# A change to a kernel

A Trainium2 kernel in Tile. Each change is traced through the code before it is run; then its result is given, and at the end why.

## The reference

~~~python
import math
import jax, jax.numpy as jnp
from jax import lax
import numpy as np
D_MODEL = 1024
BATCH = 1
SEQ = 1024
DEPTH = 1
CHUNK = 64
HEAD_DIM = 64
POOL_WINDOWS = (2, 4, 8, 16)
POOL_WIDTH = D_MODEL // 4
POOL_GROUP = POOL_WIDTH // len(POOL_WINDOWS)
DSA_WIDTH = 3 * D_MODEL // 8
DSA_HEADS = DSA_WIDTH // HEAD_DIM
FOX_WIDTH = 3 * D_MODEL // 8
FOX_HEADS = FOX_WIDTH // HEAD_DIM
MIX_WIDTH = POOL_WIDTH + DSA_WIDTH + FOX_WIDTH
IDX_HEADS = 8
IDX_DIM = 32
DSA_TOPK_MAX = 256
DSA_QBLOCK = 32
FOX_QBLOCK = 128
RMS_EPS = 1e-6
IN_SIZES = (
    POOL_WIDTH, POOL_WIDTH,
    DSA_WIDTH, DSA_WIDTH, DSA_WIDTH, DSA_WIDTH,
    IDX_HEADS * IDX_DIM, IDX_DIM, IDX_HEADS,
    FOX_WIDTH, FOX_WIDTH, FOX_WIDTH, FOX_WIDTH,
    FOX_HEADS,
)
IN_COLS = 2 * POOL_WIDTH + 4 * DSA_WIDTH + IDX_HEADS * IDX_DIM + IDX_DIM + IDX_HEADS + 4 * FOX_WIDTH + FOX_HEADS
kernel_name = 'hybrid_pool_dsa_fox_chunk_causal'
def rmsnorm(x, g):
    xf = x.astype(jnp.float32)
    y = xf * lax.rsqrt(jnp.mean(xf * xf, axis=-1, keepdims=True) + RMS_EPS)
    return (y * g.astype(jnp.float32)).astype(x.dtype)
def split_columns(z):
    parts = []
    off = 0
    for n in IN_SIZES:
        parts.append(z[..., off:off + n])
        off += n
    return parts
def pool_mixer(v, w_grp, scale):
    B, L, _ = v.shape
    vf = v.astype(jnp.float32)
    cs = jnp.pad(jnp.cumsum(vf, axis=1), ((0, 0), (1, 0), (0, 0)))
    t = jnp.arange(L)
    outs = []
    for gi, w in enumerate(POOL_WINDOWS):
        sl = slice(gi * POOL_GROUP, (gi + 1) * POOL_GROUP)
        c = cs[:, :, sl]
        lo = jnp.maximum(t + 1 - w, 0)
        win_sum = c[:, t + 1] - c[:, lo]
        cnt = (t + 1 - lo).astype(jnp.float32)[None, :, None]
        outs.append(win_sum / cnt - vf[:, :, sl])
    p = jnp.stack(outs, axis=2).astype(v.dtype)
    y = jnp.einsum('blgc,gcd->blgd', p, w_grp).reshape(B, L, POOL_WIDTH)
    return y * scale
def dsa_mixer(q, k, v, iq, ik, iw, topk):
    B, L, H, dh = q.shape
    n_blocks = L // DSA_QBLOCK
    key_pos = jnp.arange(L)
    sm_scale = 1.0 / math.sqrt(dh)
    gather = jax.vmap(lambda arr, idx: arr[idx])
    def block(bi):
        start = bi * DSA_QBLOCK
        qb = lax.dynamic_slice_in_dim(q, start, DSA_QBLOCK, axis=1)
        iqb = lax.dynamic_slice_in_dim(iq, start, DSA_QBLOCK, axis=1)
        iwb = lax.dynamic_slice_in_dim(iw, start, DSA_QBLOCK, axis=1)
        qpos = start + jnp.arange(DSA_QBLOCK)
        limit = (qpos // CHUNK + 1) * CHUNK
        dots = jnp.einsum('bqhd,bsd->bqhs', iqb, ik).astype(jnp.float32)
        score = jnp.einsum('bqh,bqhs->bqs', iwb.astype(jnp.float32), jax.nn.relu(dots))
        admissible = key_pos[None, None, :] < limit[None, :, None]
        score = jnp.where(admissible, score, -jnp.inf)
        _, sel = lax.top_k(score, topk)
        valid = sel < limit[None, :, None]
        kg = gather(k, sel)
        vg = gather(v, sel)
        s = jnp.einsum('bqhd,bqkhd->bqhk', qb, kg).astype(jnp.float32) * sm_scale
        s = jnp.where(valid[:, :, None, :], s, -jnp.inf)
        p = jax.nn.softmax(s, axis=-1).astype(v.dtype)
        return jnp.einsum('bqhk,bqkhd->bqhd', p, vg)
    o = lax.map(block, jnp.arange(n_blocks))
    return jnp.transpose(o, (1, 0, 2, 3, 4)).reshape(B, L, H, dh)
def fox_mixer(q, k, v, log_f):
    B, L, H, dh = q.shape
    sm_scale = 1.0 / math.sqrt(dh)
    F = jnp.transpose(jnp.cumsum(log_f, axis=1), (0, 2, 1))
    outs = []
    for bi in range(L // FOX_QBLOCK):
        s0 = bi * FOX_QBLOCK
        e = s0 + FOX_QBLOCK
        s = jnp.einsum('bqhd,bkhd->bhqk', q[:, s0:e], k[:, :e]).astype(jnp.float32) * sm_scale
        s = s + F[:, :, s0:e, None] - F[:, :, None, :e]
        mask = jnp.arange(s0, e)[:, None] >= jnp.arange(e)[None, :]
        s = jnp.where(mask[None, None], s, -jnp.inf)
        p = jax.nn.softmax(s, axis=-1).astype(v.dtype)
        outs.append(jnp.einsum('bhqk,bkhd->bqhd', p, v[:, :e]))
    return jnp.concatenate(outs, axis=1)
def setup_inputs(seed: int = 0) -> dict:
    key = jax.random.key(seed)
    ks = jax.random.split(key, 9)
    x = jax.random.normal(ks[0], (BATCH, SEQ, D_MODEL), jnp.float32)
    w_in = jax.random.normal(ks[1], (DEPTH, D_MODEL, IN_COLS), jnp.float32) * D_MODEL ** -0.5
    norm_g = 1.0 + 0.02 * jax.random.normal(ks[2], (DEPTH, D_MODEL), jnp.float32)
    pool_w = jax.random.normal(ks[3], (DEPTH, len(POOL_WINDOWS), POOL_GROUP, POOL_GROUP), jnp.float32) * POOL_GROUP ** -0.5
    pool_scale = 1.0 + 0.1 * jax.random.normal(ks[4], (DEPTH, POOL_WIDTH), jnp.float32)
    fox_bf = 3.0 + 0.5 * jax.random.normal(ks[5], (DEPTH, FOX_HEADS), jnp.float32)
    w_out = jax.random.normal(ks[6], (DEPTH, MIX_WIDTH, D_MODEL), jnp.float32) * MIX_WIDTH ** -0.5
    final_g = 1.0 + 0.02 * jax.random.normal(ks[7], (D_MODEL,), jnp.float32)
    return {'x': x, 'w_in': w_in, 'norm_g': norm_g, 'pool_w': pool_w, 'pool_scale': pool_scale,
            'fox_bf': fox_bf, 'w_out': w_out, 'final_g': final_g}
def reference(x, w_in, norm_g, pool_w, pool_scale, fox_bf, w_out, final_g):
    B, L, _ = x.shape
    topk = min(DSA_TOPK_MAX, L // 4)
    idx_w_scale = IDX_HEADS ** -0.5
    for layer in range(DEPTH):
        h = rmsnorm(x, norm_g[layer])
        z = jnp.einsum('bld,dc->blc', h, w_in[layer])
        (pv, pg, dq, dk, dv, dg, iq, ik, iw, fq, fk, fv, fg, ff) = split_columns(z)
        a_out = pool_mixer(pv, pool_w[layer], pool_scale[layer]) * jax.nn.silu(pg)
        b_o = dsa_mixer(dq.reshape(B, L, DSA_HEADS, HEAD_DIM), dk.reshape(B, L, DSA_HEADS, HEAD_DIM),
                        dv.reshape(B, L, DSA_HEADS, HEAD_DIM), iq.reshape(B, L, IDX_HEADS, IDX_DIM),
                        ik, iw * idx_w_scale, topk)
        b_out = b_o.reshape(B, L, DSA_WIDTH) * jax.nn.silu(dg)
        log_f = jax.nn.log_sigmoid(ff.astype(jnp.float32) + fox_bf[layer].astype(jnp.float32))
        c_o = fox_mixer(fq.reshape(B, L, FOX_HEADS, HEAD_DIM), fk.reshape(B, L, FOX_HEADS, HEAD_DIM),
                        fv.reshape(B, L, FOX_HEADS, HEAD_DIM), log_f)
        c_out = c_o.reshape(B, L, FOX_WIDTH) * jax.nn.silu(fg)
        mixed = jnp.concatenate([a_out, b_out, c_out], axis=-1)
        x = x + jnp.einsum('blc,cd->bld', mixed, w_out[layer])
    return rmsnorm(x, final_g)
_drawn_inputs = setup_inputs
def setup_inputs(seed=0):
    import zlib
    import numpy as np
    out = dict(_drawn_inputs(seed))
    spreads = {}
    factors = {'norm_g': 5.933, 'fox_bf': 4.402, 'final_g': 2.861}
    for name, (base, spread) in spreads.items():
        noise = np.random.default_rng([zlib.crc32(name.encode()), seed]).standard_normal(out[name].shape)
        drawn = base * np.exp(spread * noise) if base else spread * noise
        out[name] = __import__('jax').numpy.asarray(drawn.astype(out[name].dtype))
    for name, factor in factors.items():
        out[name] = (out[name] * factor).astype(out[name].dtype)
    return out
~~~

## The kernel

This version passes the check below. Parts that the changes do not touch are left out, as marked.

~~~python
from contextlib import ExitStack
import concourse.bass as bass
import concourse.tile as tile
from concourse import mybir
from concourse._compat import with_exitstack
import concourse._compat as _compat
def _warn_once_fixed(msg, *args, **kwargs):
    kwargs.pop("level", None)
_compat.warn_once_per_call_stack = _warn_once_fixed
_compat.log.warn_once_per_call_stack = _warn_once_fixed
F32 = mybir.dt.float32
F32R = mybir.dt.float32r
BF = mybir.dt.bfloat16
I32 = mybir.dt.int32
AF = mybir.ActivationFunctionType
OP = mybir.AluOpType
AX = mybir.AxisListType
PSUM = bass.MemoryType.PSUM
DRAM = bass.MemoryType.DRAM
D = 1024
L = 1024
KT = 8
NT = 8
NH = 6
TOPK = 256
EPS = 1e-6
NEG = -1e30
LOW = -3.4028234663852886e38
(PV, PG, DQ, DK, DV, DG, IQ, IK, IW, FQ, FK, FV, FG, FF) = (
    0, 256, 512, 896, 1280, 1664, 2048, 2304, 2336, 2344, 2728, 3112, 3496, 3880)
PE, ACT, DVE, POOL, SP = "PE", "ACT", "DVE", "POOL", "SP"
def f32(ap):
    return ap.bitcast(F32)
class Buf:
    def __init__(self, tag, shape, dt, idx):
        self.tag, self.shape, self.dt, self.idx = tag, shape, dt, idx
        self.ap = None
        self.left = 0
        self.end = 0.0
        self.slot = None
    def __call__(self):
        return self.ap
class Slot:
    def __init__(self, space, off, size):
        self.space, self.off, self.size = space, off, size
        self.free = 0.0
        self.cur = None
        self.over = []
class Tag:
    def __init__(self, name, phase):
        self.name, self.phase = name, phase
        self.slots = []
        self.made = 0
        self.given = 0
        self.low = 0
        self.out = set()
class Op:
    __slots__ = ("eng", "fn", "dur", "pr", "seq", "deps", "bufs", "outs", "end", "left", "bytes", "lag", "tr", "lock")
class Plan:
    SLACK = 0.3
    LAT = {PE: 0.25, ACT: 0.2, DVE: 0.2, POOL: 0.2, SP: 0.1}
    def __init__(self):
        self.tags, self.ops, self.bufs = {}, [], []
        self.last_w, self.readers = {}, {}
        self.seq = 0
        self.spaces = {}
    def tag(self, name, space, size, offs, phase=0):
        t = self.tags.setdefault(name, Tag(name, phase))
        for o in offs:
            t.slots.append(Slot(space, o, size))
    def link(self):
        every = [(t, s) for t in self.tags.values() for s in t.slots]
        for t, s in every:
            s.over = [(t2, s2) for t2, s2 in every if s2 is not s and s2.space == s.space
                      and s2.off < s.off + s.size and s.off < s2.off + s2.size]
    def new(self, tag, shape, dt=F32):
        t = self.tags[tag]
        b = Buf(t, shape, dt, t.made)
        t.made += 1
        return b
    def op(self, eng, fn, dur, r=(), w=(), pr=0.0, nbytes=0, lag=0.0, tr=False, lock=False):
        o = Op()
        o.eng, o.fn, o.dur, o.pr, o.seq, o.bytes, o.lag = eng, fn, dur, pr, self.seq, nbytes, lag
# ... lines 84 to 117 left out
        best, at = None, 0.0
# ... lines 119 to 236 left out
    def emit(self, order):
        for o in order:
            for b in o.bufs:
                if b.ap is None:
                    self.place(b)
            o.fn()
def t_act(n, psum=False, acc=False):
    return (0.052 if psum else 0.094) + n / 1200.0 + (0.193 if acc else 0.0)
def t_dve(n, two=False, acc=False, fast=1):
    return (0.13 if two else 0.07) + n / 960.0 / fast + (0.065 if acc else 0.0) + 0.002
def t_pool(n):
    return 0.1 + n * 2.1 / 960.0
def t_mm(n):
    return 0.0675 if n < 0 else max(n * 0.41667e-3 + 0.0135, 0.107)
@with_exitstack
def tile_trunk(ctx: ExitStack, tc: tile.TileContext, x, w_in, norm_g, pool_w, pool_scale,
# ... lines 253 to 258 left out
    P = Plan()
    KB = 1024
    def lay(space, base, items, phase=0):
        for name, size, n in items:
            P.tag(name, space, size, [base + size * q for q in range(n)], phase)
            base += size * n
        return base
# ... lines 266 to 272 left out
    NC_ = 672
# ... lines 274 to 287 left out
    lay("F", f1 + 9 * KB + 4160, [("pq", 4160, 2), ("pw", KB, 1)], 1)
    lay("F", f1, [("mask", 9 * KB, 1)], 2)
    f3 = lay("F", f1 + 9 * KB, [("P", 2 * KB, 12), ("nf", 4 * KB, 2), ("ot", 2 * KB, 2), ("gt", 2 * KB, 2),
                                ("rx", 2 * KB, 2)], 2)
# ... lines 292 to 303 left out
    FSZ, RSZ = max(f2, f3) + 4160, r3
    P.tag("pv", "F", 4160, [FSZ - 4160, f1 + 9 * KB], 1)
    sb = ctx.enter_context(tc.tile_pool(name="sb", bufs=1))
    pp = ctx.enter_context(tc.tile_pool(name="pp", bufs=1, space=PSUM))
    scr = ctx.enter_context(tc.tile_pool(name="scr", bufs=1, space=DRAM))
    FA = sb.tile([128, FSZ // 4], F32, name="FA")
    RA = sb.tile([128, RSZ // 4], F32R, name="RA")
    P.spaces["F"], P.spaces["R"] = FA, RA
    P.spaces["PS"] = [pp.tile([128, 512], F32, name=f"bank{i}") for i in range(8)]
    def dram(name, shape, dt=F32):
        return scr.tile(shape, dt, name=name)
    def ld(dst, src, nbytes, r=(), w=(), pr=0.0):
        def fn():
            o, i = dst(), src()
            if o.dtype == F32R:
                o = f32(o)
            if i.dtype == F32R:
                i = f32(i)
            nc.sync.dma_start(o, i)
        P.op(SP, fn, 0.6, r, w, pr, nbytes)
    A = lambda fn, n, r, w, pr=0.0, psum=False, acc=False: P.op(ACT, fn, t_act(n, psum, acc), r, w, pr)
    V = lambda fn, n, r, w, pr=0.0, two=False, acc=False, fast=1, lock=None: P.op(
        DVE, fn, t_dve(n, two, acc, fast), r, w, pr, lock=(two or fast > 1) if lock is None else lock)
    G = lambda fn, n, r, w, pr=0.0: P.op(POOL, fn, t_pool(n), r, w, pr, lock=n > 4)
    M = lambda fn, n, r, w, pr=0.0: P.op(PE, fn, t_mm(n), r, w, pr, tr=n < 0)
    PR_NORM, PR_EV, PR_PJ = 0.0, -10.0, 10.0
    PR_DOT, PR_SEL, PR_W, PR_AT = 1.0, 5.0, 1.5, 2.0
    cc = P.new("c", [128, NC_])
    cpos = [0]
    def carve(n, dt=F32):
        w = n if dt != BF else n // 2
        o = cpos[0]
        cpos[0] += w
        assert cpos[0] <= NC_
        k = (cc, "c", o)
        def ap():
            a = cc()[:, o:o + w]
            return a if dt == F32 else a.bitcast(dt)
        return ap, k
    ident, k_ident = carve(128)
    iot, k_iot = carve(128)
    identb, k_identb = carve(128, BF)
    cmask, k_cmask = carve(128)
    half, k_half = carve(1)
    bfb, k_bfb = carve(NH)
    lom, k_lom = carve(1)
    for r, c in ((0, 0.0), (32, -1.0), (64, 0.0), (96, -1.0)):
        G(lambda r=r, c=c: nc.gpsimd.memset(lom()[r:r + 32], c), 1, [], [k_lom])
    xt0 = P.new("xt", [128, D])
    for u in range(2):
        ld(lambda u=u: xt0()[:, u * 512:u * 512 + 512], lambda u=u: x[0:128, u * 512:u * 512 + 512], 262144,
           w=[(xt0, u)], pr=-100)
    G(lambda: nc.gpsimd.iota(iot(), pattern=[[1, 128]], base=0, channel_multiplier=-1,
                             allow_small_or_imprecise_dtypes=True), 128, [], [k_iot])
    V(lambda: nc.vector.tensor_scalar(ident(), iot(), 0.0, None, op0=OP.is_equal), 128, [k_iot], [k_ident], -50)
# ... lines 359 to 365 left out
    ld(lambda: grow()[:, :D], lambda: norm_g[0:1, :], 4096, w=[(grow, 0)], pr=-101)
    G(lambda: nc.gpsimd.memset(grow()[:, D:], 1.0), 60, [], [(grow, 1)], -99)
    for u in range(2):
        P.op(PE, lambda u=u: nc.tensor.matmul(gb[u](), grow()[:, D:], grow()[:, u * 512:u * 512 + 512], start=True,
                                              stop=True), 1.7, [(grow, 0), (grow, 1)], [gb[u]], -99)
    ld(bfb, lambda: bass.AP(tensor=fox_bf.tensor, offset=fox_bf.offset, ap=[[0, 128], [1, NH]]), 3000, w=[k_bfb],
       pr=50)
    G(lambda: nc.gpsimd.memset(half(), -0.5), 1, [], [k_half])
    V(lambda: nc.vector.tensor_scalar(cmask(), iot(), 0.0, NEG, op0=OP.is_gt, op1=OP.mult), 128, [k_iot], [k_cmask],
      20)
    hT = [P.new("hT", [128, 2, KT, 512], F32R) for _ in range(2)]
    def hs(i):
        return hT[i // 4], slice(i % 4 * 128, i % 4 * 128 + 128)
    def split_w(Wh, Wl, src, c0, n, kw, kh, eng=POOL, pr=PR_W, rt="raw"):
        raw = P.new(rt, [128, 4, n])
        s = slice(4 * kh, 4 * kh + 4)
        kk = (kw, "w", kh, c0)
        ld(raw, lambda: src[kh * 512:kh * 512 + 512, c0:c0 + n].rearrange("(k p) c -> p k c", p=128), 512 * n * 4,
           w=[raw], pr=pr)
        A(lambda: nc.scalar.activation(Wh()[:, s, :], raw(), AF.Copy), 4 * n, [raw], [kk + ("h",)], pr)
        P.op(eng, lambda: (nc.gpsimd if eng == POOL else nc.vector).tensor_tensor(
            Wl()[:, s, :], raw(), f32(Wh()[:, s, :]), op=OP.subtract),
            t_pool(4 * n) if eng == POOL else t_dve(4 * n, True), [raw, kk + ("h",)], [kk + ("l",)], pr)
    def wkeys(kw, kh, cols):
        return [(kw, "w", kh, c, t) for c in cols for t in "hl"]
    def chunk(cols, pr=PR_W, engs=None, rts=None):
        W = P.new("Wt", [128, 2, KT, 384], F32R)
# ... lines 393 to 403 left out
    def mm3(p, n, a_h, a_l, b_h, b_l, keys, pr, first, last):
        def one(fa, fb, st, sp):
            M(lambda: nc.tensor.matmul(p()[:, :n], fa(), fb(), start=st, stop=sp), n, keys, [p], pr)
        one(a_h, b_h, first, False)
        one(a_h, b_l, False, False)
        one(a_l, b_h, False, last)
    def tokproj(i, W, pr):
        Wt, n, starts = W
        p = P.new("pj", [128, 512])
        H, t = hs(i)
        for k in range(KT):
            mm3(p, n, lambda k=k: H()[:, 0, k, t], lambda k=k: H()[:, 1, k, t],
                lambda k=k: Wt()[:, 0, k, :n], lambda k=k: Wt()[:, 1, k, :n],
                [(H, i, k // 4, "h"), (H, i, k // 4, "l")] + wkeys(Wt, k // 4, starts), pr, k == 0, k == KT - 1)
        return p
    def rstd(ss, k_ss, pr, more=0):
# ... lines 420 to 423 left out
        for e in range(1, more + 1):
            V(lambda e=e: nc.vector.scalar_tensor_tensor(v(), ss()[:, e:e + 1], 1.0 / D, v(), op0=OP.mult, op1=OP.add),
              1, [k_ss[e], (b, 0)], [(b, 0)], pr, two=True)
        P.op(POOL, lambda: nc.gpsimd.tensor_tensor(r0(), v(), half(), op=OP.pow), 0.5, [(b, 0), k_half], [(b, 1)], pr)
        V(lambda: nc.vector.tensor_scalar(a(), v(), -0.5, None, op0=OP.mult), 1, [(b, 0)], [(b, 2)], pr)
        V(lambda: nc.vector.tensor_scalar(a(), a(), r0(), r0(), op0=OP.mult, op1=OP.mult), 1, [(b, 1), (b, 2)],
# ... lines 430 to 433 left out
    def norm(i):
        pr = PR_NORM + i * 0.01
# ... lines 436 to 456 left out
        for u in range(2):
# ... lines 458 to 465 left out
            V(lambda p=p, u=u, hh=hh, H=H, t=t: nc.vector.tensor_tensor(
                H()[:, 1, 4 * u:4 * u + 4, t], p(), f32(hh()), op=OP.subtract),
              512, [p, (H, i, u, "h")], [(H, i, u, "l")], pr)
    KI = P.new("KI", [128, L], F32R)
    FFA, k_FFA = carve(NT * NH)
    SC = {i: P.new(f"sc{i}", [128, (i + 1) * 128]) for i in range(2, NT)}
    iwb, _ = carve(NT * 8)
    Z = {}
    def idx_proj(i, W):
        pr = PR_NORM + i * 0.01 + 0.005
        p = tokproj(i, W, pr)
        zo = 0 if i > 1 else 256
        z = P.new("z", [128, 302]) if i > 1 else P.new("zs", [128, 46])
        Z[i] = z
        A(lambda: nc.scalar.activation(z(), p()[:, zo:302], AF.Copy), 302 - zo, [p], [z], pr, psum=True)
        G(lambda: nc.gpsimd.tensor_tensor(FFA()[:, i * NH:i * NH + NH], z()[:, 296 - zo:302 - zo], bfb(), op=OP.add), 6,
          [z, k_bfb], [(cc, "ff", i)], pr + 0.5)
        G(lambda: nc.gpsimd.tensor_scalar(iwb()[:, 8 * i:8 * i + 8], z()[:, 288 - zo:296 - zo], 8.0 ** -0.5, None,
                                          op0=OP.mult), 8, [z], [(cc, "iw", i)], pr + 0.5)
    def rep(i, h0, n, pr):
        zt = P.new("zt", [128, 1, 128])
        z0 = 0 if i > 1 else 8
        G(lambda: nc.gpsimd.tensor_copy(
            zt()[:, :n, :].rearrange("p h (a b) -> p h a b", b=32),
            Z[i]()[:, 32 * (h0 - z0):32 * (h0 - z0 + n)].rearrange("p (h b) -> p h b", b=32)[:, :, None, :]
            .to_broadcast([128, n, 4, 32])), 61 * n, [Z[i]], [zt], pr)
        return zt
    def idx_k(i):
        pr = PR_NORM + i * 0.01 + 0.006
        zt = rep(i, 8, 1, pr)
        pk = P.new("pn", [128, 512])
        M(lambda: nc.tensor.transpose(pk()[:, :128], zt()[:, 0, :], ident()), -128, [zt, k_ident], [pk], pr)
        kk = lambda: KI()[:, i * 128:i * 128 + 128]
        A(lambda: nc.scalar.activation(kk(), pk()[:, :128], AF.Copy), 128, [pk], [(KI, i)], pr, psum=True)
        V(lambda: nc.vector.scalar_tensor_tensor(kk(), f32(kk()), lom(), pk()[:, :128], op0=OP.mult, op1=OP.add), 128,
          [pk, (KI, i), k_lom], [(KI, i)], pr)
    def idx_tile(i):
        pr = PR_DOT + i * 0.01
        QI = P.new("QI", [128, 8, 128], F32R)
# ... lines 505 to 509 left out
        A(lambda: nc.scalar.activation(qn()[:, 0], pq(), AF.Copy), 256, [pq], [(qn, 0)], pr, psum=True)
        V(lambda: nc.vector.tensor_tensor(qn()[:, 1], pq(), f32(qn()[:, 0]), op=OP.subtract), 256, [pq, (qn, 0)],
          [(qn, 1)], pr)
        d = dram(f"qi{i}", [2, 2, 128, 128])
# ... lines 514 to 520 left out
        for c in range(0, n, 512):
# ... lines 522 to 524 left out
            for h in range(8):
# ... lines 526 to 533 left out
                if h == 0:
                    V(lambda rl=rl, w=w, acc=acc, wc=wc: nc.vector.tensor_scalar(acc(), rl()[:, :w], wc(), None,
                                                                                 op0=OP.mult), w,
                      [rl, (cc, "iw", i)], [ka], pr, two=True, fast=2)
                else:
                    V(lambda rl=rl, w=w, acc=acc, wc=wc: nc.vector.scalar_tensor_tensor(
                        acc(), rl()[:, :w], wc(), acc(), op0=OP.mult, op1=OP.add), w, [rl, (cc, "iw", i), ka], [ka],
                      pr, two=True)
        G(lambda: nc.gpsimd.memset(SC[i]()[0:64, n - 64:n], LOW), 32,
          [], [(SC[i], c) for c in range(0, n, 512)], pr)
    def sck(i):
        return [(SC[i], c) for c in range(0, (i + 1) * 128, 512)]
    nf_d = dram("nf_d", [NH, L])
    def forget():
        pr = PR_DOT
        N = NT * NH
# ... lines 550 to 584 left out
    def vtile(p, Vb, pr):
        pv = lambda: p()[:, :384].rearrange("p (a b c) -> p a b c", b=2, c=64)
        vv = lambda: Vb().rearrange("p (a b c) -> p a b c", b=4, c=64)
        A(lambda: nc.scalar.activation(vv()[:, :, 0:4:3, :], pv(), AF.Copy), 384, [p], [(Vb, "h")], pr, psum=True)
        V(lambda: nc.vector.tensor_tensor(vv()[:, :, 1:3, :], pv(), f32(vv()[:, :, 0:4:3, :]), op=OP.subtract), 384,
          [p, (Vb, "h")], [(Vb, "l")], pr)
    def fvproj(i, W):
        p = tokproj(i, W, PR_PJ)
        Vf[i] = P.new("V", [128, NH * 128], F32R)
        vtile(p, Vf[i], PR_EV)
    vd_d = [dram(f"vd{i}", [128, NH * 128]) for i in range(NT)]
    def dvproj(i, W):
        p = tokproj(i, W, PR_PJ)
        t = P.new("Vt", [128, NH * 128], F32R)
        vtile(p, t, PR_EV)
        ld(lambda: vd_d[i], t, 393216, r=[(t, "h"), (t, "l")], w=[("vd", i)], pr=PR_EV)
    def load_vd(i):
        Vd[i] = P.new("V", [128, NH * 128], F32R)
        ld(Vd[i], lambda: vd_d[i], 393216, r=[("vd", i)], w=[(Vd[i], "h"), (Vd[i], "l")], pr=PR_AT)
    def chan_w(col):
        Wh = P.new("Wh", [128, KT, 128], F32R)
        Wl = P.new("Wl", [128, KT, 128], F32R)
        for kh in range(2):
            raw = P.new("raw", [128, 4, 128])
            s = slice(4 * kh, 4 * kh + 4)
            ld(raw, lambda kh=kh: w_in[kh * 512:kh * 512 + 512, col:col + 128].rearrange("(k p) c -> p k c", p=128),
               262144, w=[raw], pr=PR_W)
            A(lambda raw=raw, s=s: nc.scalar.activation(Wh()[:, s, :], raw(), AF.Copy), 512, [raw], [(Wh, kh)], PR_W)
            G(lambda raw=raw, s=s: nc.gpsimd.tensor_tensor(Wl()[:, s, :], raw(), f32(Wh()[:, s, :]), op=OP.subtract),
              512, [raw, (Wh, kh)], [(Wl, kh)], PR_W)
        return Wh, Wl
    def chan_mm(W, u, then, pr=PR_PJ):
        Wh, Wl = W
        p = P.new("pj", [128, 512])
        H = hT[u]
        for k in range(KT):
            hk = [(H, i, k // 4, c) for i in range(4 * u, 4 * u + 4) for c in "hl"]
            kw = [(Wh, k // 4), (Wl, k // 4)]
            mm3(p, 512, lambda k=k: Wh()[:, k, :], lambda k=k: Wl()[:, k, :],
                lambda k=k: H()[:, 0, k, :], lambda k=k: H()[:, 1, k, :], hk + kw, pr, k == 0, k == KT - 1)
        then(u, p)
    def chan(*parts):
        W = [chan_w(col) for col, _ in parts]
        for u in range(2):
            for w, (_, then) in zip(W, parts):
                chan_mm(w, u, then)
    QKD = {}
    def qkproj(kind, col, pair, scale):
        def then(u, p):
            hl = P.new("n", [128, 2, 512], F32R)
            A(lambda: nc.scalar.activation(hl()[:, 0], p(), AF.Copy, scale=scale), 512, [p], [(hl, 0)], PR_EV, psum=True)
            V(lambda: nc.vector.scalar_tensor_tensor(hl()[:, 1], p(), scale, f32(hl()[:, 0]), op0=OP.mult,
                                                     op1=OP.subtract), 512, [p, (hl, 0)], [(hl, 1)], PR_EV)
            d = dram(f"qk_{kind}{pair}{u}", [2, 128, 512])
            QKD[kind, pair, u] = d
            ld(lambda: d.rearrange("l p c -> p l c"), hl, 524288, r=[(hl, 0), (hl, 1)], w=[("qk", kind, pair, u)],
               pr=PR_EV)
        return col + pair * 128, then
    GT = {}
    def gate(kind, col, j):
        def then(u, p):
            th = P.new("th", [128, 512])
            A(lambda: nc.scalar.activation(th(), p(), AF.Tanh, scale=0.5), 512, [p], [th], PR_EV, psum=True)
            g = th
            V(lambda: nc.vector.scalar_tensor_tensor(g(), th(), 1.0, p(), op0=OP.add, op1=OP.mult), 512, [p, th], [g],
              PR_EV)
            d = dram(f"gt_{kind}{j}{u}", [128, 512])
            GT[kind, j, u] = d
            ld(lambda: d, g, 262144, r=[g], w=[("gt", kind, j, u)], pr=PR_EV)
        return col + j * 128, then
    maskb = P.new("mask", [128, 4608], BF)
    moff = [sum(128 * (j + 1) for j in range(i)) for i in range(NT)]
    mask = [lambda i=i: maskb()[:, moff[i]:moff[i] + (i + 1) * 128] for i in range(NT)]
    def search(tiles, on_act):
        nq, a = len(tiles), "s"
        t0, _ = carve(nq)
        cn, _ = carve(nq)
        ths, _ = carve(nq)
        mi, _ = carve(nq)
        sp = P.new("sp", [128, 2, nq])
        th, nx = (lambda j=j: sp()[:, j, :] for j in range(2))
        k = lambda nm, c=None: (cc, "s" + a, nm, c)
        for c, i in enumerate(tiles):
            n = (i + 1) * 128
            G(lambda c=c, i=i, n=n: nc.gpsimd.memset(ths()[:, c:c + 1],
                                                     float(n - (2 * TOPK if i in on_act else TOPK)) + 0.5), 1, [],
              [k("ths")], 0)
        pr = PR_SEL
        kth, kx = ((sp, j) for j in range(2))
        kmi = k("mi")
        V(lambda: nc.vector.tensor_copy(th(), ths()), nq, [k("ths")], [kth], pr)
        def count(t, kt):
            for c, i in sorted(enumerate(tiles), key=lambda x: x[1] not in on_act):
                n = (i + 1) * 128
                s = (lambda: 0.0) if t is None else (lambda c=c: t()[:, c:c + 1])
                if i in on_act:
                    jk = P.new("jka", [128, n], BF)
                    P.op(ACT, lambda c=c, i=i, jk=jk, s=s: nc.scalar.activation(jk(), SC[i](), AF.Sign, bias=s(), scale=-1.0,
                                                                         accum_out=cn()[:, c:c + 1]), t_act(n, acc=True) + 0.12,
                      sck(i) + kt, [jk, k("cn", c)], pr)
                else:
                    jk = P.new("jkv", [128, n], BF)
                    V(lambda c=c, i=i, jk=jk, s=s: nc.vector.tensor_scalar(jk(), SC[i](), s(), None, op0=OP.is_lt,
                                                                           op1=OP.add, accum_out=cn()[:, c:c + 1]), n,
                      sck(i) + kt, [jk, k("cn", c)], pr, acc=True)
        kcn = [k("cn", c) for c in range(nq)]
        i32 = lambda ap: ap.bitcast(I32)
        count(None, [])
        V(lambda: nc.vector.tensor_tensor(i32(mi()), cn(), th(), op=OP.is_gt), nq, kcn + [kth], [kmi], pr)
        V(lambda: nc.vector.tensor_scalar(i32(mi()), i32(mi()), -1.0, None, op0=OP.mult), nq, [kmi], [kmi], pr)
        V(lambda: nc.vector.tensor_scalar(i32(t0()), i32(mi()), 1 << 30, None, op0=OP.bitwise_xor), nq, [kmi],
          [k("t0")], pr)
        kc = k("t0")
        for b in range(30, -1, -1):
            count(t0, [kc])
            V(lambda b=b: nc.vector.tensor_scalar(i32(nx()), i32(t0()), (1 << b) >> 1, None, op0=OP.bitwise_xor), nq,
              [kc], [kx], pr)
            V(lambda: nc.vector.tensor_tensor(i32(mi()), cn(), th(), op=OP.is_gt), nq, kcn + [kth], [kmi], pr)
            V(lambda b=b: nc.vector.scalar_tensor_tensor(i32(t0()), i32(mi()), b, i32(nx()), op0=OP.logical_shift_left,
                                                         op1=OP.bitwise_xor), nq, [kmi, kx], [kc], pr)
        return t0, kc, cn, a
    def finish(tiles, on_act, t, kt, cn, a):
        pr = PR_SEL
        v = nc.vector
        na = len(on_act)
        nz, knz = carve(na)
        ta = lambda: t()[:, :na]
        V(lambda: v.tensor_scalar(nz().bitcast(I32), ta().bitcast(I32), 0x7fffffff, None, op0=OP.bitwise_and), na,
          [kt], [knz], pr)
        V(lambda: v.tensor_scalar(nz(), nz(), 2.0 ** -126, None, op0=OP.is_ge), na, [knz], [knz], pr)
        V(lambda: v.tensor_tensor(ta(), ta(), nz(), op=OP.mult), na, [kt, knz], [kt], pr)
        for c, i in sorted(enumerate(tiles), key=lambda x: x[1]):
            fix = i in on_act
            n = (i + 1) * 128
            tc_ = lambda c=c: t()[:, c:c + 1]
            cg = lambda c=c: cn()[:, c:c + 1]
            kcg = (cc, "s" + a, "cn", c)
            g = P.new("rl", [128, n], BF)
            S = SC[i]
            def gt():
                V(lambda g=g, S=S, tc_=tc_, cg=cg: v.tensor_scalar(g(), S(), tc_(), None, op0=OP.is_gt, op1=OP.add,
                                                                   accum_out=cg()), n, sck(i) + [kt], [g, kcg], pr,
                  acc=True)
            gt()
            if fix:
                up, kup = carve(1)
                se, kse = carve(1)
                V(lambda up=up, tc_=tc_: v.tensor_scalar(up().bitcast(I32), tc_().bitcast(I32), 0x7fffffff, None,
                                                         op0=OP.bitwise_and), 1, [kt], [kup], pr)
                V(lambda up=up, tc_=tc_: v.scalar_tensor_tensor(up(), up(), 2.0 ** -24 + 2.0 ** -47, tc_(),
                                                                op0=OP.mult, op1=OP.add), 1, [kt, kup], [kup], pr)
                V(lambda se=se, cg=cg: v.tensor_scalar(se(), cg(), TOPK - 0.5, None, op0=OP.is_gt), 1, [kcg], [kse],
                  pr)
                V(lambda up=up, se=se: v.tensor_tensor(up(), up(), se(), op=OP.mult), 1, [kup, kse], [kup], pr)
                V(lambda se=se: v.tensor_scalar(se(), se(), -1.0, 1.0, op0=OP.mult, op1=OP.add), 1, [kse], [kse], pr)
                V(lambda se=se, up=up, tc_=tc_: v.scalar_tensor_tensor(tc_(), tc_(), se(), up(), op0=OP.mult,
                                                                       op1=OP.add), 1, [kt, kse, kup], [kt], pr)
                gt()
            nd, knd = carve(1)
            V(lambda nd=nd, cg=cg: v.tensor_scalar(nd(), cg(), -1.0, float(TOPK), op0=OP.mult, op1=OP.add), 1, [kcg],
              [knd], pr)
            eq = P.new("rl", [128, n], BF)
            V(lambda eq=eq, S=S, tc_=tc_: v.tensor_scalar(eq(), S(), tc_(), None, op0=OP.is_equal), n, sck(i) + [kt],
              [eq], pr, fast=2)
            V(lambda eq=eq, S=S: v.tensor_tensor_scan(S(), eq(), eq(), 0.0, op0=OP.add, op1=OP.max), 2 * n, [eq],
              sck(i), pr)
            V(lambda eq=eq, S=S, nd=nd: v.scalar_tensor_tensor(eq(), S(), nd(), eq(), op0=OP.is_le, op1=OP.mult), n,
              sck(i) + [knd, eq], [eq], pr, two=True)
            V(lambda eq=eq, g=g: v.scalar_tensor_tensor(g(), eq(), 1.0, g(), op0=OP.subtract, op1=OP.add), n, [eq, g],
              [g], pr, two=True)
            V(lambda g=g, i=i: v.tensor_scalar(mask[i](), g(), -NEG, None, op0=OP.mult), n, [g], [(maskb, i)], pr,
              fast=4)
    def small_masks():
        for i in range(2):
            G(lambda i=i: nc.gpsimd.memset(mask[i](), 0.0), 64, [], [(maskb, i)], PR_SEL)
            G(lambda i=i: nc.gpsimd.memset(mask[i]()[0:64, i * 128 + 64:i * 128 + 128], NEG), 32, [], [(maskb, i)],
              PR_SEL)
    mix_d = [dram(f"mix{g}", [KT, 128, 512]) for g in range(2)]
    def load_k(kind, pair, u, pr):
        d = QKD[kind, pair, u]
        k = P.new("ks", [128, 2, 512], F32R)
        for e in range(2):
            ld(lambda e=e: k()[64 * e:64 * e + 64], lambda e=e: bass.AP(
                tensor=d.tensor, offset=d.offset + e * 65536, ap=[[512, 64], [32768, 2], [1, 512]]), 262144,
               [("qk", kind, pair, u)], [(k, e)], pr)
        return k
    def load_q(kind, pair, u, pr):
        d = QKD[kind, pair, u]
        q = P.new("q", [128, 4, 512], F32R)
        for e in range(2):
            ld(lambda e=e: q()[64 * e:64 * e + 64], lambda: bass.AP(
                tensor=d.tensor, offset=d.offset, ap=[[512, 64], [32768, 4], [1, 512]]), 524288,
               [("qk", kind, pair, u)], [(q, e)], pr)
        return q
    unit_no = [0]
    def attend(kind, pair, VV):
        ks = []
        for g in range(2):
            ks.append(load_k(kind + "k", pair, g, PR_AT + (unit_no[0] + 1) * 0.01))
            unit(kind, pair, g, ks, VV)
    def unit(kind, pair, g, ks, VV):
        fox = kind == "f"
        unit_no[0] += 1
        pr0 = PR_AT + unit_no[0] * 0.01
        q = load_q(kind + "q", pair, g, pr0)
        sm = P.new("sm", [128, 4, 2, 2])
        os = []
        for hd in range(2):
            pr = pr0 + hd * 0.004
            h = 2 * pair + hd
            w = (g + 1) * 512
            if fox:
                nf = P.new("nf", [128, L])
                ld(lambda nf=nf: nf()[:, :w], lambda h=h: bass.AP(tensor=nf_d.tensor, offset=nf_d.offset + h * L,
                                                                  ap=[[0, 128], [1, w]]), 512 * w, ["nf_d"],
                   [(nf, b) for b in range(4 * g + 4)], pr)
            mx = P.new("mx", [128, 4, 2])
            nm = P.new("nm", [128, 4])
            Ps = []
            for j in range(3, -1, -1):
                t = 4 * g + j
                Ps.insert(0, [])
                for u in range(g + 1):
                    n = min(512, (t + 1) * 128 - u * 512)
                    Pt = P.new("P", [128, 512])
                    Ps[0].append(Pt)
                    s = P.new("s", [128, 512])
                    dg = fox and u == g
                    k = ks[u]
                    kk = [(k, e) for e in range(2)] + [(q, e) for e in range(2)]
                    M(lambda s=s, k=k, n=n, j=j, hd=hd: nc.tensor.matmul(
                        s()[:, :n], q()[:, hd, j * 128:j * 128 + 128], k()[:, hd, :n], start=True, stop=False),
                      n, kk, [s], pr)
                    M(lambda s=s, k=k, n=n, j=j, hd=hd: nc.tensor.matmul(
                        s()[:, :n], q()[:, 2 + hd, j * 128:j * 128 + 128], k()[:, hd, :n],
                        start=False, stop=True), n, kk, [s], pr)
                    if dg:
                        G(lambda nf=nf, t=t: nc.gpsimd.tensor_tensor(
                            nf()[:, t * 128:t * 128 + 128], nf()[:, t * 128:t * 128 + 128], cmask(), op=OP.add), 128,
                          [(nf, t), k_cmask], [(nf, t)], pr)
                    bias = nf if fox else mask[t]
                    V(lambda s=s, Pt=Pt, n=n, u=u, j=j, mx=mx, bias=bias: nc.vector.tensor_tensor_reduce(
                        Pt()[:, :n], s()[:, :n], bias()[:, u * 512:u * 512 + n], 1.0, LOW,
                        OP.add, OP.max, mx()[:, j, u:u + 1]), n,
                      [s] + ([(nf, b) for b in range(4 * u, min(4 * u + 4, t + 1))] if fox else [(maskb, t)]),
                      [Pt, (mx, j, u)], pr)
            km = [(mx, j, u) for j in range(4) for u in range(g + 1)]
            V(lambda mx=mx, nm=nm: nc.vector.tensor_reduce(nm(), mx()[:, :, :g + 1], axis=AX.X, op=OP.max,
                                                           negate=True), 8, km, [nm], pr)
            for j in range(4):
                for u in range(g + 1):
                    n = min(512, (4 * g + j + 1) * 128 - u * 512)
                    A(lambda Pt=Ps[j][u], n=n, j=j, u=u, hd=hd, nm=nm: nc.scalar.activation(
                        Pt()[:, :n], Pt()[:, :n], AF.Exp, bias=nm()[:, j:j + 1], accum_out=sm()[:, j, hd, u:u + 1]),
                      n, [Ps[j][u], nm], [Ps[j][u], (sm, j, hd, u)], pr, acc=True)
            o = P.new("o", [128, 512])
            os.append(o)
            nkb = 4 * g + 4
            v = lambda kb, h=h: VV[kb]()[:, h * 128:h * 128 + 128]
            for kbs in [(kb,) for kb in range(nkb - 2)] + [(nkb - 2, nkb - 1)]:
                pt = P.new("pt", [128, 512])
                cols = []
                for kb in kbs:
                    j0 = max(0, kb - 4 * g)
                    d = 256 if kb == nkb - 1 else 0
                    cols.append((kb, j0, slice(j0 * 128 - d, 512 - d)))
                    for j in range(j0, 4):
                        M(lambda pt=pt, j=j, d=d, Pt=Ps[j][kb // 4], c=kb % 4 * 128: nc.tensor.transpose(
                            pt()[:, j * 128 - d:j * 128 - d + 128], Pt()[:, c:c + 128], ident()), -128,
                          [Ps[j][kb // 4], k_ident], [pt], pr)
                ph = P.new("ph", [128, 512], F32R)
                pl = P.new("pl", [128, 512], F32R)
                c = slice(min(x.start for _, _, x in cols), 512)
                n = 512 - c.start
                A(lambda ph=ph, pt=pt, c=c: nc.scalar.activation(ph()[:, c], pt()[:, c], AF.Copy), n, [pt], [ph],
                  pr, psum=True)
                V(lambda ph=ph, pl=pl, pt=pt, c=c: nc.vector.tensor_tensor(pl()[:, c], pt()[:, c], f32(ph()[:, c]),
                                                                           op=OP.subtract), n, [pt, ph], [pl], pr)
                for kb, j0, c in cols:
                    kv = [(VV[kb], "h"), (VV[kb], "l")]
                    M(lambda o=o, v=v, ph=ph, c=c, j0=j0, kb=kb: nc.tensor.matmul(
                        o()[:, j0 * 128:], v(kb), ph()[:, c], start=(kb == 0), stop=False), 512 - j0 * 128, kv + [ph], [o],
                      pr)
                for kb, j0, c in cols:
                    kv = [(VV[kb], "h"), (VV[kb], "l")]
                    M(lambda o=o, v=v, pl=pl, c=c, j0=j0, kb=kb, nkb=nkb: nc.tensor.matmul(
                        o()[:, j0 * 128:], v(kb), pl()[:, c], start=False, stop=(kb == nkb - 1)), 512 - j0 * 128,
                      kv + [pl], [o], pr)
        pr = pr0 + 0.005
# ... lines 874 to 894 left out
        for hd in range(2):
            a, b = (slice(0, 64), slice(64, 128)) if hd == 0 else (slice(64, 128), slice(0, 64))
            A(lambda hd=hd, a=a, b=b: nc.scalar.activation(ot()[a], os[hd]()[b], AF.Copy, scale=0.5), 512,
              [os[hd]], [(ot, hd)], pr0 + 0.004, psum=True)
            V(lambda hd=hd, a=a: nc.vector.scalar_tensor_tensor(ot()[a], os[hd]()[a], 0.5, ot()[a], op0=OP.mult,
                                                                op1=OP.add), 512, [os[hd], (ot, hd)], [(ot, hd)],
              pr0 + 0.004)
        ko = [(ot, 0), (ot, 1)]
        G(lambda: nc.gpsimd.tensor_tensor(ot(), ot(), gt(), op=OP.mult), 512, ko + [gt], ko, pr)
        G(lambda: nc.gpsimd.tensor_tensor(ot(), ot(), rx(), op=OP.mult), 512, ko + [(rx, 0), (rx, 1)], ko, pr)
        kt = (2 if kind == "d" else 5) + pair
        ld(lambda: mix_d[g][kt], ot, 262144, ko, [("mix", kt, g)], pr)
    def pool_setup():
        pr = PR_SEL
        wcol, kwc = carve(2)
        for m in range(2):
            for s in range(2):
                G(lambda m=m, s=s: nc.gpsimd.memset(wcol()[s * 64:s * 64 + 64, m:m + 1], float(2 << (2 * m + s))), 1,
                  [], [kwc], pr)
        rcol, krc = carve(2)
        V(lambda: nc.vector.reciprocal(rcol(), wcol()), 16, [kwc], [krc], pr)
        ic, kic = carve(32)
        for m in range(2):
            G(lambda m=m: nc.gpsimd.iota(ic()[:, 16 * m:16 * m + 16], pattern=[[1, 16]], base=1, channel_multiplier=0,
                                         allow_small_or_imprecise_dtypes=True), 16, [], [kic], pr)
            V(lambda m=m: nc.vector.tensor_scalar(ic()[:, 16 * m:16 * m + 16], ic()[:, 16 * m:16 * m + 16],
                                                  wcol()[:, m:m + 1], None, op0=OP.min), 16, [kic, kwc], [kic], pr)
        V(lambda: nc.vector.reciprocal(ic(), ic()), 256, [kic], [kic], pr)
        psc, kps = carve(2)
        ld(psc, lambda: pool_scale[0].rearrange("(m p) -> p m", p=128), 1024, w=[kps], pr=pr)
        V(lambda: nc.vector.tensor_scalar(psc(), psc(), 0.5, None, op0=OP.mult), 2, [kps], [kps], pr)
        pw = P.new("pw", [128, 2, 128])
        G(lambda: nc.gpsimd.memset(pw(), 0.0), 128, [], [pw], pr)
        for gi in range(4):
            s = (gi % 2) * 64
            ld(lambda s=s, gi=gi: pw()[s:s + 64, gi // 2, s:s + 64], lambda gi=gi: pool_w[0, gi], 16384, w=[pw], pr=pr)
        return (rcol, krc), (ic, kic), (psc, kps), pw
    def pool_tile(m, consts):
        (rcol, krc), (ic, kic), (psc, kps), pw = consts
        pr = PR_DOT + 0.5
        W = 16 + L
        v, s1, s2 = P.new("pv", [128, W]), P.new("pq", [128, W]), P.new("pq", [128, W])
        for tl in (v, s1, s2):
            G(lambda tl=tl: nc.gpsimd.memset(tl()[:, :16], 0.0), 8, [], [(tl, "z")], pr)
        def then(u, p):
            A(lambda: nc.scalar.activation(v()[:, 16 + u * 512:16 + u * 512 + 512], p(), AF.Copy), 512, [p],
              [(v, u)], PR_EV, psum=True)
        chan((PV + m * 128, then))
        kv = [(v, 0), (v, 1), (v, "z")]
        def add(dst, src, sh, r0, r1):
            ksrc = kv if src is v else [(src, "d"), (src, "z")]
            G(lambda: nc.gpsimd.tensor_tensor(dst()[r0:r1, 16:], src()[r0:r1, 16:], src()[r0:r1, 16 - sh:W - sh],
                                              op=OP.add), 800, ksrc, [(dst, "d")], pr)
        def cp():
            G(lambda: nc.gpsimd.tensor_copy(s2()[0:64, 16:], s1()[0:64, 16:]), 412, [(s1, "d")], [(s2, "d")], pr)
        add(s1, v, 1, 0, 128)
        if m == 0:
# ... lines 952 to 959 left out
        V(lambda: nc.vector.scalar_tensor_tensor(pm(), s2()[:, 16:], rcol()[:, m:m + 1], v()[:, 16:], op0=OP.mult,
                                                 op1=OP.subtract), 1024, kv + [(s2, "d"), krc], kp, pr, two=True)
        V(lambda: nc.vector.tensor_tensor(pm()[:, :16], s2()[:, 16:32], ic()[:, 16 * m:16 * m + 16], op=OP.mult), 16,
          [(s2, "d"), kic] + kp, kp, pr)
        V(lambda: nc.vector.tensor_tensor(pm()[:, :16], pm()[:, :16], v()[:, 16:32], op=OP.subtract), 16, kv + kp, kp,
          pr)
        for u in range(2):
# ... lines 967 to 974 left out
    def load_wo():
        n = [0]
        WO = [P.new("WO", [128, 2, KT, 512], F32R) for _ in range(2)]
        for c in range(8):
            for kh in range(2):
# ... lines 980 to 987 left out
                A(lambda raw=raw, s=s, W=W, ws=ws: nc.scalar.activation(W()[:, 0, s, ws], raw(), AF.Copy), 512, [raw],
                  [(W, c % 4, kh, "h")], pr)
                eng, te = ((nc.gpsimd, t_pool(512)) if (c + kh) % 2 else (nc.vector, t_dve(512, True)))
                P.op(POOL if (c + kh) % 2 else DVE,
                     lambda raw=raw, s=s, W=W, ws=ws, eng=eng: eng.tensor_tensor(W()[:, 1, s, ws], raw(),
                                                                            f32(W()[:, 0, s, ws]), op=OP.subtract),
                     te, [raw, (W, c % 4, kh, "h")], [(W, c % 4, kh, "l")], pr)
        return WO
    def outproj(i, WO, fgb):
        pr = PR_PJ + i * 0.01
# ... lines 998 to 1004 left out
        A(lambda: nc.scalar.activation(mh(), m(), AF.Copy), 1024, km, [mh], pr)
        G(lambda: nc.gpsimd.tensor_tensor(ml(), m(), f32(mh()), op=OP.subtract), 1024, km + [mh], [ml], pr)
        y = P.new("y", [128, D])
        xr = P.new("xr", [128, D])
# ... lines 1009 to 1011 left out
        for e, (c0, n) in enumerate(segs):
# ... lines 1013 to 1019 left out
            V(lambda p=p, c=c, n=n: nc.vector.tensor_tensor(y()[:, c], p()[:, :n], xr()[:, c], op=OP.add), n,
              [p, (xr, e)], [(y, e)], PR_EV, two=False)
        ss = P.new("ss", [128, 3])
        ky = [(y, e) for e in range(len(segs))]
        if last:
            yg = P.new("y", [128, D])
            kg = [(yg, e) for e in range(3)]
            for e, (c0, n) in enumerate(segs):
# ... lines 1028 to 1030 left out
                mul = G if e == 0 else V
                eng = nc.gpsimd if e == 0 else nc.vector
                mul(lambda c=c, eng=eng: eng.tensor_tensor(yg()[:, c], y()[:, c], fgb()[:, c], op=OP.mult), n,
                    [ky[e], fgb], [kg[e]], pr)
# ... lines 1035 to 1038 left out
        if last:
            A(lambda: nc.scalar.activation(yg()[:, 0:416], yg()[:, 0:416], AF.Copy, scale=r()), 416, [kg[0], kr],
              [(yg, 3)], pr)
            P.op(ACT, lambda: nc.scalar.dma_start(out[i * 128:i * 128 + 128, 0:416], yg()[:, 0:416]), 0.1, [(yg, 3)], [],
                 pr)
            V(lambda: nc.vector.tensor_scalar(yg()[:, 416:], yg()[:, 416:], r(), None, op0=OP.mult), 608, kg + [kr],
              [(yg, 4)], pr, fast=2)
            ld(lambda: out[i * 128:i * 128 + 128, 416:], lambda: yg()[:, 416:], 311296, [(yg, 4)], [], pr)
        else:
            V(lambda: nc.vector.scalar_tensor_tensor(y(), y(), r(), fgb(), op0=OP.mult, op1=OP.mult), 1024,
              ky + [kr, fgb], ky, pr, two=True)
            ld(lambda: out[i * 128:i * 128 + 128, :], y, 524288, ky, [], pr)
    Wi = chunk([(IQ, 256), (IK, 40), (FF, 6)], -1, ((DVE, POOL), (DVE, DVE), (POOL, POOL), (POOL, POOL)),
# ... lines 1052 to 1091 left out
    WO = load_wo()
    fgb = P.new("fgb", [128, D])
    ld(fgb, lambda: bass.AP(tensor=final_g.tensor, offset=final_g.offset, ap=[[0, 128], [1, D]]), 524288, w=[fgb],
       pr=PR_PJ)
# ... lines 1096 to 1101 left out
_INS = ["x", "w_in", "norm_g", "pool_w", "pool_scale", "fox_bf", "w_out", "final_g"]
def kernel(**inputs):
# ... lines 1104 to 1108 left out
    for name in _INS:
        a = np.ascontiguousarray(inputs[name])
        arrays[f"in_{name}_dram"] = a
        args.append(nc.dram_tensor(f"in_{name}_dram", a.shape, mybir.dt.from_np(a.dtype),
                                   kind="ExternalInput").ap())
    args.append(nc.dram_tensor("out_0_dram", (1, L, D), F32, kind="ExternalOutput").ap())
# ... lines 1115 to 1119 left out
~~~

## The check

Each version is built for the chip and then run in the instruction-level simulator with its race detector on. The run must end, and the outputs must be finite and agree with the reference within bounds. A version can fail by a data race, a semaphore race, a deadlock, NaN or inf, wrong values, a read of memory that it has not written, or a refusal by the build. The simulator fills memory that was never written with NaN and refuses most reads of bytes that still belong to an earlier tile. Tile gives a tile its slot at its first write; tiles of one tag take their slots in the order in which the code first writes them, while other ready work may be reordered; a deadlock over slots is found when the kernel is built.

## Change 1, to the kernel above

~~~diff
--- before.py
+++ after.py
@@ -709,6 +709,8 @@
         na = len(on_act)
         nz, knz = carve(na)
         ta = lambda: t()[:, :na]
+        nb, knb = carve(1)
+        G(lambda: nc.gpsimd.memset(nb(), NEG), 1, [], [knb], pr)
         V(lambda: v.tensor_scalar(nz().bitcast(I32), ta().bitcast(I32), 0x7fffffff, None, op0=OP.bitwise_and), na,
           [kt], [knz], pr)
         V(lambda: v.tensor_scalar(nz(), nz(), 2.0 ** -126, None, op0=OP.is_ge), na, [knz], [knz], pr)
@@ -750,10 +752,9 @@
               sck(i), pr)
             V(lambda eq=eq, S=S, nd=nd: v.scalar_tensor_tensor(eq(), S(), nd(), eq(), op0=OP.is_le, op1=OP.mult), n,
               sck(i) + [knd, eq], [eq], pr, two=True)
-            V(lambda eq=eq, g=g: v.scalar_tensor_tensor(g(), eq(), 1.0, g(), op0=OP.subtract, op1=OP.add), n, [eq, g],
-              [g], pr, two=True)
-            V(lambda g=g, i=i: v.tensor_scalar(mask[i](), g(), -NEG, None, op0=OP.mult), n, [g], [(maskb, i)], pr,
-              fast=4)
+            A(lambda g=g: nc.scalar.activation(g(), g(), AF.Identity, bias=nb(), scale=-NEG), n, [g, knb], [g], pr)
+            V(lambda eq=eq, g=g, i=i: v.scalar_tensor_tensor(mask[i](), eq(), -NEG, g(), op0=OP.mult, op1=OP.add), n,
+              [eq, g], [(maskb, i)], pr, two=True)
     def small_masks():
         for i in range(2):
             G(lambda i=i: nc.gpsimd.memset(mask[i](), 0.0), 64, [], [(maskb, i)], PR_SEL)
~~~

### Trace

1. The diff, in order.
- Hunk 1, in `finish`: `nb, knb = carve(1)` takes one more fp32 column of the constant tile `cc`, and a Pool `memset` sets it to `NEG`.
- Hunk 2 removes two DVE operations per tile: `g = (eq - 1) + g`, and `mask[i] = g * -NEG`.
- Hunk 2 adds an ACT `Identity` with `scale=-NEG, bias=nb()`, in place on `g`. It then adds a DVE `scalar_tensor_tensor` writing `mask[i]` as `eq * -NEG + g`. No tag, PSUM bank or shape changes.

2. Does the extra column fit `assert cpos[0] <= NC_` with `NC_ = 672`? Printed carves: 128+128+64+128+1+6+1 = 456 up to `lom`; `FFA` 48 and `iwb` 64 give 568. For six tiles, `search` adds 24, giving 592. `pool_setup` adds 2+2+32+2 = 38, giving 630. `finish` adds na + 2·na + 6, so with na = 6 the sum is 654, and 655 with `nb`. Carves inside left-out lines such as `forget` cannot be counted. The printed lines show no overflow.

3. Is `nb` written before it is read? The memset writes `[knb]`; the activation lists `[g, knb]` as reads, so the plan records the dependency under the same key. The bias is a `[128,1]` fp32 SBUF pointer, which ScalarE takes. Pool writes SBUF, not PSUM. Closed.

4. Are the cross-engine accesses to `g` ordered? `gt()` on DVE writes `[g, kcg]`, the ACT operation reads and writes `g`, and the final DVE operation reads `[eq, g]`. On a fixed tile, the second `gt()` precedes the ACT operation in program order and writes the same key. Tile also tracks the real access patterns of `FA`. No race shows. The tile `g` stays live until its last listed reader, so its slot is still its own.

5. What did the old arithmetic store? `g` and `eq` hold 0 or 1 in `BF` (`P.new("rl", [128, n], BF)`). The values of `eq - 1 + g` are:
- key above threshold: g=1, eq=0, giving 0;
- selected equal key: g=0, eq=1, giving 0;
- any other key: -1.

Each is exact in bf16. Multiplying by 1e30 afterwards gives 0 or bf16(-1e30).

6. What does the new arithmetic store? The Trainium skill's ScalarE page gives one fp32 fused multiply-add for scale and bias. For g=1, 1e30 − 1e30 = 0 exactly, as both constants are the same fp32 number. For g=0, the result is −1e30, written into the bf16 tile `g`. Since 2^99 = 6.338253e29, 1e30 = 1.577722·2^99. With seven fraction bits, 0.577722·128 = 73.948 rounds to 74, so the stored value is −1.578125·2^99 = −1.000256e30.

7. The last operation then computes in fp32, per the skill's VectorE page:
- above threshold: 0·1e30 + 0 = 0;
- unselected: 0 − 1.000256e30, masked as before;
- selected equal key: 1e30 − 1.000256e30 = −2.56e26 instead of 0.

Rounding the result to bf16 does not bring it back to 0. Were the earlier write to truncate, the stored value would be −1.5703125·2^99 and the residue about +4.7e27, also not 0.

8. Does a selected equal key occur? `search` sets bits so that `t0` becomes the largest value for which the count below it stays within n − 256, which is the 256th largest score. Strictly greater keys therefore number at most 255, and `nd = 256 - count` is at least 1. `eq` is 1 at the key that equals the threshold, and `S <= nd` keeps it. The `fix` path adjusts a Sign-derived threshold to the same end. So essentially every row of tiles 2 to 7 has at least one such key.

9. What follows in `unit`? `bias = nf if fox else mask[t]` is added to the scores, the maximum is subtracted, and `Exp` follows. A score near −2.56e26 gives exp = 0, so the 256th key drops out of the softmax, in 768 rows and six heads. `norm_g` is scaled by 5.933, which makes the logits large and the softmax peaked. Wherever the dropped key carries most weight (about one in 256 row-heads if unrelated to score rank, some 18 of 4608), that head's output is replaced outright. Other rows lose smaller shares. All values remain finite.

10. Weighing: ordering, operands and the printed space sum are sound. The bf16 rounding before cancellation is certain on every schedule and removes a selected key. The forecast is finite wrong outputs; the remaining doubt is the looseness of the bounds.

Verdict before the run: it gives wrong values (chance of passing: 8 in 100).

### Result

The version gave wrong values.

~~~text
output 0 (1, 1024, 1024): relative error 4.074e-02 (under 2e-2 is asked for); farthest at (0, 688, 882): -0.06957705318927765 for 4.838732719421387
~~~

## Trying a fix

Steps 6 and 7 found this: `g` in BF holds -1.000256e30, so `eq * -NEG + g` leaves -2.56e26, not 0. Output 0's 4.074e-02 against 2e-2 follows; row 688 lies in tile 5. The repair needs a magnitude exact in bf16.

~~~diff
--- before.py
+++ after.py
@@ -711,5 +711,5 @@
         ta = lambda: t()[:, :na]
         nb, knb = carve(1)
-        G(lambda: nc.gpsimd.memset(nb(), NEG), 1, [], [knb], pr)
+        G(lambda: nc.gpsimd.memset(nb(), -2.0 ** 100), 1, [], [knb], pr)
         V(lambda: v.tensor_scalar(nz().bitcast(I32), ta().bitcast(I32), 0x7fffffff, None, op0=OP.bitwise_and), na,
           [kt], [knz], pr)
@@ -753,6 +753,6 @@
             V(lambda eq=eq, S=S, nd=nd: v.scalar_tensor_tensor(eq(), S(), nd(), eq(), op0=OP.is_le, op1=OP.mult), n,
               sck(i) + [knd, eq], [eq], pr, two=True)
-            A(lambda g=g: nc.scalar.activation(g(), g(), AF.Identity, bias=nb(), scale=-NEG), n, [g, knb], [g], pr)
-            V(lambda eq=eq, g=g, i=i: v.scalar_tensor_tensor(mask[i](), eq(), -NEG, g(), op0=OP.mult, op1=OP.add), n,
+            A(lambda g=g: nc.scalar.activation(g(), g(), AF.Identity, bias=nb(), scale=2.0 ** 100), n, [g, knb], [g], pr)
+            V(lambda eq=eq, g=g, i=i: v.scalar_tensor_tensor(mask[i](), eq(), 2.0 ** 100, g(), op0=OP.mult, op1=OP.add), n,
               [eq, g], [(maskb, i)], pr, two=True)
     def small_masks():
~~~

A power of two needs no fraction bits, so `g` stores 0 or -2^100 exactly in bf16, and adding `eq` times 2^100 gives exactly 0 for a selected equal key. Unselected keys get about -1.27e30, finite and as dead in `Exp` as -1e30. Operations, keys, tiles and space stay as in the run that already finished without a race. The remaining doubt is a second numeric fault that the large error hid. Chance of passing: 95 in 100.

The patched version passed the check.

The patched version passed, so the finite wrong values are gone; it was not run on a chip. The patch cures the fault and adds no order. It keeps the ACT step and one DVE step, and gives up only the value `NEG` for masked keys in tiles 2 to 7. No run tested the three constants one by one. `small_masks` and `cmask` cancel nothing, so the printed code shows no further place to mend.

## Why change 1 failed

A large constant that is stored in a tile cancels against the same constant later only if the tile's dtype holds it exactly. The rule is arithmetic from the code's dtypes. Before the change `g` held only 1, 0 or −1, and the scaling by `-NEG` came last, so no rounded constant had to cancel.

The ScalarE and VectorE pages of the Trainium skill give fp32 compute inside, so on a chip too the bf16 store of −1e30 would leave a residue (not run).

The trace in hindsight. The forecast was right. Steps 6 to 8 decided it: the bf16 store of −1e30, the residue, and the argument that a selected key sits on the threshold in essentially every row of tiles 2 to 7. Recounted, these hold: 73.948 rounds to 74, the residue is 2.56e26, truncation would leave about 4.7e27, and 4608/256 is 18.

Step 2 could count only printed carves and took na as 6; the failing version ran through to its outputs, so the column fits. The doubt in step 10 over loose bounds is settled: the error is about twice the bound. The estimate of 18 row-heads in step 9 remains a guess that the message neither confirms nor refutes. The pass of the patched version, which changes only the constants, bears out the cancellation as the cause.

To carry over. When a mask is rebuilt as large constants that must cancel, check that the constant is exact in the dtype of each tile that holds it in between, or that the value which must cancel it is the rounded one; a constant that rounding to bf16 has changed does not cancel against its fp32 value.
